# A change to a kernel

A Trainium2 kernel in Tile. Each change is traced through the code before it is run; then its result is given, and at the end why.

## The inputs

From the reference program:

~~~python
D_MODEL = 1024
BATCH = 1
SEQ = 1024
DEPTH = 1
GRID_W = 64
CTX_LEN = 256
D_BRANCH = D_MODEL // 2
NA_HEAD_DIM = 64
NA_HEADS = D_BRANCH // NA_HEAD_DIM
WIN_ROWS = 8
WIN_COLS = 16
Q_COLS = 16
BAND_COLS = min(Q_COLS + WIN_COLS, GRID_W)
SHORT_CONV_W = 3
CONF_CONV_W = 31
N_BRANCH = 3
EPS = 1e-6
NEG_INF = -1e30
A_Q = 0 * D_BRANCH
A_K = 1 * D_BRANCH
A_V = 2 * D_BRANCH
A_Z = 3 * D_BRANCH
B_B = 4 * D_BRANCH
B_C = 5 * D_BRANCH
B_V = 6 * D_BRANCH
B_Z = 7 * D_BRANCH
C_GLU = 8 * D_BRANCH
C_Z = 10 * D_BRANCH
GATES = 11 * D_BRANCH
D_IN = GATES + N_BRANCH * D_MODEL
kernel_name = 'hybrid_na_shortconv_conformer_dit'
_drawn_inputs = setup_inputs
def setup_inputs(seed: int = 0) -> dict:
    key = jax.random.key(seed)
    ks = jax.random.split(key, 20)
    def nrm(k, shape, scale):
        return jax.random.normal(k, shape, jnp.float32) * scale
    return {
        'x': nrm(ks[0], (BATCH, SEQ, D_MODEL), 1.0),
        'c': nrm(ks[1], (BATCH, D_MODEL), 1.0),
        'ctx': nrm(ks[2], (BATCH, CTX_LEN, D_MODEL), 1.0),
        'c_ctx': nrm(ks[3], (D_MODEL,), 1.0),
        'norm_g': 1.0 + nrm(ks[4], (DEPTH, D_MODEL), 0.05),
        'w_ada': nrm(ks[5], (DEPTH, D_MODEL, 3 * D_MODEL), D_MODEL ** -0.5),
        'b_ada': nrm(ks[6], (DEPTH, 3 * D_MODEL), 0.02),
        'w_in': nrm(ks[7], (DEPTH, D_MODEL, D_IN), D_MODEL ** -0.5),
        'q_norm_g': 1.0 + nrm(ks[8], (DEPTH, NA_HEAD_DIM), 0.05),
        'k_norm_g': 1.0 + nrm(ks[9], (DEPTH, NA_HEAD_DIM), 0.05),
        'rpb': nrm(ks[10], (DEPTH, NA_HEADS, 2 * WIN_ROWS - 1, 2 * WIN_COLS - 1), 0.1),
        'conv_short_w': nrm(ks[11], (DEPTH, SHORT_CONV_W, D_BRANCH), SHORT_CONV_W ** -0.5),
        'conv_conf_w': nrm(ks[12], (DEPTH, CONF_CONV_W, D_BRANCH), CONF_CONV_W ** -0.5),
        'conv_conf_b': nrm(ks[13], (DEPTH, D_BRANCH), 0.02),
        'ln_conf_g': 1.0 + nrm(ks[14], (DEPTH, D_BRANCH), 0.05),
        'ln_conf_b': nrm(ks[15], (DEPTH, D_BRANCH), 0.02),
        'w_out_a': nrm(ks[16], (DEPTH, D_BRANCH, D_MODEL), D_BRANCH ** -0.5),
        'w_out_b': nrm(ks[17], (DEPTH, D_BRANCH, D_MODEL), D_BRANCH ** -0.5),
        'w_out_c': nrm(ks[18], (DEPTH, D_BRANCH, D_MODEL), D_BRANCH ** -0.5),
        'w_o': nrm(ks[19], (DEPTH, D_MODEL, D_MODEL), D_MODEL ** -0.5),
    }
def setup_inputs(seed=0):
    import zlib
    import numpy as np
    out = dict(_drawn_inputs(seed))
    spreads = {}
    factors = {'ctx': 3.369,
     'q_norm_g': 8.0,
     'k_norm_g': 8.0,
     'rpb': 49.503,
     'conv_conf_b': 8.0,
     'ln_conf_g': 7.172,
     'ln_conf_b': 27.228}
    for name, (base, spread) in spreads.items():
        noise = np.random.default_rng([zlib.crc32(name.encode()), seed]).standard_normal(out[name].shape)
        drawn = base * np.exp(spread * noise) if base else spread * noise
        out[name] = __import__('jax').numpy.asarray(drawn.astype(out[name].dtype))
    for name, factor in factors.items():
        out[name] = (out[name] * factor).astype(out[name].dtype)
    return out
~~~

## The kernel

This version passes the check below. Parts that the changes do not touch are left out, as marked.

~~~python
from contextlib import ExitStack
import concourse.bass as bass
import concourse.tile as tile
from concourse import mybir
from concourse._compat import with_exitstack
from concourse.masks import make_identity
F32 = mybir.dt.float32
F32R = mybir.dt.float32r
BF16 = mybir.dt.bfloat16
AF = mybir.ActivationFunctionType
ALU = mybir.AluOpType
AX = mybir.AxisListType
PSUM = bass.MemoryType.PSUM
DRAM = bass.MemoryType.DRAM
P = 128
D = 1024
KT = 8
S = 1024
L = 256
EPS = 1e-6
HD = 64
# ... lines 22 to 27 left out
FIRST_COL = (0, 8, 0)
BIAS_AT = (SPAN, 0, SPAN + 256)
SLOTS = 20
WARM = 10
NT = 2
ROWS = 15
# ... lines 34 to 39 stand in the diff
CTX_ROWS = {5: 4, 4: 5, 3: 6, 2: 7, 1: 7, 0: 7}
@with_exitstack
def tile_hybrid(ctx: ExitStack, tc, x, xT, cx, cond, crow, ng, w_ada, b_ada, wqkv, wz,
                wout, wo, qg, kg, rpbs, mask, cs, cf, cfb, lng, lnb, out):
    nc = tc.nc
    pe, act, dve, pool = nc.tensor, nc.scalar, nc.vector, nc.gpsimd
    cst = ctx.enter_context(tc.tile_pool(name="cst", bufs=1))
    hp_pool = ctx.enter_context(tc.tile_pool(name="hT", bufs=1, reuse_waits="tile"))
# ... lines 48 to 51 left out
    wp = wctx.enter_context(tc.tile_pool(name="w", bufs=9, side="right"))
    dram = ctx.enter_context(tc.tile_pool(name="dram", bufs=1, space=DRAM))
    mctx = ExitStack()
    ps_m = mctx.enter_context(tc.tile_pool(name="ps_m", bufs=2, space=PSUM))
# ... lines 56 to 61 left out
    def const(src, shape, name):
        t = cst.tile(shape, F32, name=name)
        nc.sync.dma_start(t, src)
        return t
    def rsqrt_mean(dst, ss, n, k):
        pool.tensor_scalar(out=dst, in0=ss, scalar1=1.0 / n, scalar2=EPS, op0=ALU.mult, op1=ALU.add)
        state["pow"] = pool.tensor_tensor(out=dst, in0=dst, in1=half_neg[:, :k], op=ALU.pow)
    def split_chunk(src, n, lo_eng, raw=None):
        wp = state["wp"]
        if raw is None:
            raw = wp.tile([P, 384], F32, tag="wr", name="wr", bufs=3)
            nc.sync.dma_start(raw[:, :n], src)
        hi = wp.tile([P, 384], F32R, tag="wh", name="wh")
        act.copy(hi[:, :n], raw[:, :n])
# ... lines 76 to 85 stand in the diff
        return parts
    def mm3(ps, terms):
        n = len(terms)
        for i, (ah, al, bh, bl) in enumerate(terms):
            pe.matmul(ps, ah, bh, start=i == 0, stop=False)
            pe.matmul(ps, ah, bl, start=False, stop=False)
            pe.matmul(ps, al, bh, start=False, stop=i == n - 1)
    def qkv_weights(hp):
        return [split_chunk(wqkv[hp, :, k * 384 : (k + 1) * 384], 384, (dve, pool)[k % 2]) for k in range(KT)]
    vd = [dram.tile([S, P], F32, name=f"vd{i}") for i in range(4)]
    yad = [dram.tile([P, S], F32, name=f"yad{i}") for i in range(4)]
    ud = [dram.tile([P, S], F32, name=f"ud{i}") for i in range(4)]
    zad = [dram.tile([P, S], F32, name=f"zad{i}") for i in range(4)]
    zbd = [dram.tile([P, S], F32, name=f"zbd{i}") for i in range(4)]
    ysd = [dram.tile([P, S], F32, name=f"ysd{i}") for i in range(4)]
    zcd = [dram.tile([P, S], F32, name=f"zcd{i}") for i in range(4)]
    cvd = [dram.tile([P, S], F32, name=f"cvd{i}") for i in range(4)]
    gd = [dram.tile([P, S], F32, name=f"gd{i}") for i in range(3 * KT)]
# ... lines 104 to 112 stand in the diff
            if i % 2 == 0:
                yield "bz", i, i + 1
            yield "b_start", i, None
            yield two_gates()
            yield "b_end", i, next(g)
        for i in range(4):
# ... lines 119 to 130 stand in the diff
    def qkv(hp, w=None, cts=None, first=(), mid=None):
        w = w or qkv_weights(hp)
        qT = a1.tile([P, QB, P], F32, tag="qT", name="qT")
        kT = a1.tile([P, 8, P], F32, tag="kT", name="kT")
        kcT = a1.tile([P, L], F32, tag="kcT", name="kcT")
        tms = []
        def image(ts):
            for t in ts:
# ... lines 139 to 141 left out
                else:
                    ps = ps_m.tile([P, 512], F32, tag="m", name="ps")
                    mm3(ps[:, :384], [(hcols(0, k, sl), hcols(1, k, sl), w[k][0], w[k][1]) for k in range(KT)])
                tm = a1.tile([P, 256], F32, tag="tm", name="tm", bufs=5)
                raw = a1.tile([P, 384], F32, tag="raw", name="raw", bufs=3)
                act.copy(raw, ps[:, :384])
                norm(raw[:, :256], tm, 4)
                nc.scalar.dma_start(vd[hp][sl, :], raw[:, 256:])
                tms.append(tm)
                if t % 4 == 3:
# ... lines 152 to 156 left out
                    act.activation(qT[:, :, hf * HD : hf * HD + HD], ps.rearrange("p (j n) -> p j n", j=8), AF.Identity, scale=qg8)
# ... lines 158 to 161 left out
                    act.activation(kT[:, :, hf * HD : hf * HD + HD], ps.rearrange("p (j n) -> p j n", j=8), AF.Identity, scale=kgn)
                    tms.clear()
        def values():
            vb = a1.tile([P, 8, P], F32, tag="vb", name="vb")
            vsrc = vd[hp].rearrange("(r j c) d -> j r c d", r=16, j=8, c=8)
            for j in range(8):
                state["vb"] = nc.sync.dma_start(vb[:, j, :], vsrc[j])
            return vb
        def context():
            if not state["vc"]:
                a1.tile([P, 2 * L], F32R, tag="cht", name="cht", bufs=4)
            state["vc"] = 1
            vc = [a1.tile([P, 2, P], F32R, tag=f"vc{h}", name="vc") for h in range(2)]
            pc = [ps_m.tile([P, 512], F32, tag="m", name="psc"), ps_q.tile([P, 512], F32, tag="q", name="psc")]
# ... lines 176 to 190 left out
            for t in range(2):
                tm = a1.tile([P, 256], F32, tag="tm", name="tmc", bufs=5)
                raw = a1.tile([P, 384], F32, tag="raw", name="rawc", bufs=3)
                act.copy(raw[:, :256], pc[t][:, :256])
                norm(raw[:, :P], tm[:, :P], 2)
                pe.transpose(out=pst_[:, t * P : (t + 1) * P], in_=tm[:, :P], identity=ident)
                raws.append(raw)
            state["kc"] = state["pow"], state["red"], state["sq"]
            act.activation(kcT, pst_[:, :L], AF.Identity, scale=kgn)
            for t, raw in enumerate(raws):
                for h in range(2):
                    hs = slice(h * HD, h * HD + HD)
                    hi, lo = vc[h][:, t, hs], vc[h][:, t, HD - h * HD : P - h * HD]
                    src = raw[:, P + h * HD : P + h * HD + HD]
                    act.copy(hi, src)
                    with tc.issue_after(state["kc"][0].ins):
                        pool.tensor_tensor(out=lo, in0=src, in1=hi.bitcast(F32), op=ALU.subtract)
# ... lines 208 to 212 left out
        else:
            image(range(CTX_AT[hp]))
            vc = context()
            image(range(CTX_AT[hp], 8))
        vb = values()
        state[hp] = (qT, kT, kcT, vb, vc)
    def norm(ps, dst, n):
        sq = a1.tile([P, 256], F32, tag="sqh", name="sqh", bufs=1)
        state["sq"] = act.activation(sq[:, : n * HD], ps, AF.Square)
        ss = cst.tile([P, 4], F32, tag="ssh", name="ssh", bufs=3)
        state["red"] = dve.tensor_reduce(out=ss[:, :n], in_=sq[:, : n * HD].rearrange("p (h d) -> p h d", d=HD), axis=AX.X, op=ALU.add)
        rsqrt_mean(ss[:, :n], ss[:, :n], HD, n)
        dve.tensor_tensor(out=dst.rearrange("p (h d) -> p h d", d=HD), in0=ps.rearrange("p (h d) -> p h d", d=HD),
                          in1=ss[:, :n].rearrange("p (h o) -> p h o", o=1).broadcast_to([P, n, HD]), op=ALU.mult)
    hlf = [[hp_pool.tile([P, 2, 512], F32R, name=f"ha{k}") for k in range(KT)]]
    def hcols(part, k, sl):
        o = sl.start // 512
        return hlf[o][k][:, part, sl.start - o * 512 : sl.stop - o * 512]
    chd = dram.tile([KT, P, 2 * L], F32, name="chd")
    def tmp(name="tmp"):
        return rp.tile([P, 512], F32, tag="tmp", name=name)
    mkd = dram.tile([2, P, MASK_N], F32, name="mkd")
    rpd = dram.tile([8, HD, 16, IMG_W], F32, name="rpd")
    def eight_columns():
        nc.sync.dma_start(mkd.rearrange("w (h c) n -> h w (c n)", c=8), mask.rearrange("h (r w c) n -> (h r) w (c n)", w=2, c=8))
        nc.sync.dma_start(rpd.rearrange("a (r c) k m -> (a r) (c k m)", c=8),
                          rpbs.rearrange("a (r w c) k m -> w (a r) (c k m)", w=2, c=8)[0])
    a1ctx = ExitStack()
    a1 = a1ctx.enter_context(tc.tile_pool(name="a1", bufs=1))
# ... lines 242 to 250 stand in the diff
        for b in range(2):
            ps = bank("gps")
            mm3(ps, [(w[k][0], w[k][1], hcols(0, k, B512[b]), hcols(1, k, B512[b])) for k in range(KT)])
            t = tmp("flt")
            act.activation(t, ps, AF.Tanh, scale=0.5)
            sg.append(t)
        yield
        w = load(wz[CA + i])
        for b in range(2):
            ps = bank("aps")
            mm3(ps, [(w[k][0], w[k][1], hcols(0, k, B512[b]), hcols(1, k, B512[b])) for k in range(KT)])
            dve.scalar_tensor_tensor(out=sg[b], in0=sg[b], scalar=1.0, in1=ps, op0=ALU.add, op1=ALU.mult)
            nc.sync.dma_start(ud[i][:, B512[b]], sg[b])
    with tc.tile_pool(name="st", bufs=1) as st, tc.tile_pool(name="ps_t", bufs=1, space=PSUM) as pst:
        zr = rp.tile([P, 512], F32R, tag="tmp", name="zr")
# ... lines 266 to 278 left out
        def silu_rows(i):
            r = st.tile([P, D], F32, name=("sc", "sc1")[i])
            for h in range(2):
# ... lines 282 to 284 left out
                if i:
                    act.copy(r[:, B512[h]], ps)
                else:
                    dve.tensor_copy(r[:, B512[h]], ps)
# ... lines 289 to 296 left out
        def load_x(src, t, x_):
            nc.sync.dma_start(x_, four(src[t * P : (t + 1) * P, :]))
            return x_
        def normed(xt, eng=dve):
            sq = st.tile([P, 2, 2, 256], BF16, tag="sq", name="sq")
            n = state["x"] = state.get("x", -1) + 1
# ... lines 303 to 305 left out
            if eng is act:
                act.activation(xt, xt, AF.Identity, scale=rs)
            else:
                eng.tensor_scalar(out=xt, in0=xt, scalar1=rs, scalar2=None, op0=ALU.mult)
            return xt
        def modulated(k, tiles, i, hi, lo, on=act, sub=dve):
            n = len(tiles) * P
            pt = pst.tile([P, 512], F32, tag="t", name="xT_ps", bufs=NT)
            for j, xt in enumerate(tiles):
                pe.transpose(out=pt[:, j * P : (j + 1) * P], in_=xt[:, k // 4, k % 4 // 2, k % 2 * P : k % 2 * P + P], identity=ident)
            a, b = A_t[:, k, i : i + 1], B_t[:, k, i : i + 1]
            act.activation(hi, pt[:, :n], AF.Identity, bias=b, scale=a)
            xh = st.tile([P, 512], F32, tag="xh", name="xh", bufs=3)
            if on is act:
                act.activation(xh[:, :n], pt[:, :n], AF.Identity, bias=b, scale=a)
            else:
                dve.tensor_scalar(out=xh[:, :n], in0=pt[:, :n], scalar1=a, scalar2=b, op0=ALU.mult, op1=ALU.add)
            sub.tensor_tensor(out=lo, in0=xh[:, :n], in1=hi.bitcast(F32), op=ALU.subtract)
# ... lines 324 to 329 left out
        wa = [load_w_ada(0)]
        scx = silu_rows(1)
        first = [ps_m.tile([P, 512], F32, tag="m", name="ps") for t in range(2)]
# ... lines 333 to 336 left out
        def image_ada(k):
            junk = st.tile([P, 2, 2, 256], BF16, tag="junk", name="junk", bufs=1)
            da = small[:, 20 + 2 * k : 22 + 2 * k]
            for j in range(2):
                dve.scalar_tensor_tensor(out=junk, in0=wa[k][j], scalar=1.0, in1=sc, op0=ALU.mult, op1=ALU.mult,
                                         accum_out=da[:, j : j + 1])
            dve.tensor_scalar(out=A_t[:, k, 0:1], in0=da[:, 0:1], scalar1=b1[:, k : k + 1], scalar2=ng_t[:, k : k + 1], op0=ALU.add, op1=ALU.mult)
            state["ada"] = dve.tensor_scalar(out=B_t[:, k, 0:1], in0=da[:, 1:2], scalar1=b_t[:, k : k + 1], scalar2=None, op0=ALU.add)
        def ctx_ada(i):
            k, j = i // 2, i % 2
            junk = st.tile([P, 2, 2, 256], BF16, tag="junk", name="junk", bufs=1)
            dve.scalar_tensor_tensor(out=junk, in0=wa[k][j], scalar=1.0, in1=scx, op0=ALU.mult, op1=ALU.mult, accum_out=dx[:, k, j : j + 1])
# ... lines 349 to 359 left out
        def load_rows(src, quarters=None):
# ... lines 361 to 364 left out
            for o in range(4):
                raw = wp.tile([P, 384], F32, tag="wr", name="wr", bufs=3)
# ... lines 367 to 371 left out
        def second(k):
# ... lines 373 to 375 left out
        for k in range(KT):
            raw = tmp("wraw")[:, :384]
# ... lines 378 to 401 left out
        late = [i ^ 1 for i in range(2 * KT) if i ^ 1 not in CTX_ROWS]
# ... lines 403 to 439 left out
    with tc.tile_pool(name="at", bufs=1, reuse_waits="tile") as at, \
            tc.tile_pool(name="ps_s", bufs=1, space=PSUM) as ps_s, \
            tc.tile_pool(name="ps_p", bufs=2, space=PSUM) as ps_p:
        mk = at.tile([P, 768], BF16, name="mk")
        o = 0
        for src, j, w, _ in KINDS:
# ... lines 446 to 462 left out
        def stacks(hp, h):
            qT, kT, kcT, vb, vc = state[hp]
            hs = slice(h * HD, h * HD + HD)
# ... lines 466 to 471 left out
            act.copy(qd[hs], qT[hs])
            act.copy(qd[os], qT[hs])
            dve.tensor_tensor(out=ql[hs], in0=qT[hs], in1=qd[hs].bitcast(F32), op=ALU.subtract)
            act.copy(kc[hs], kcT[hs])
            dve.tensor_tensor(out=kc[os], in0=kcT[hs], in1=kc[hs].bitcast(F32), op=ALU.subtract)
            act.copy(ks[hs], kT[hs])
            dve.tensor_tensor(out=ks[os], in0=kT[hs], in1=ks[hs].bitcast(F32), op=ALU.subtract)
            act.copy(vs[:, :, hs], vb[:, :, hs])
            pool.tensor_tensor(out=vs[:, :, os], in0=vb[:, :, hs], in1=vs[:, :, hs].bitcast(F32), op=ALU.subtract)
            return qd, ql, ks, kc, vs, vc[h]
        def bias_of(head):
            t = biases[head % 2]
            for r0 in (0, 6):
# ... lines 485 to 487 left out
                for hf in range(2):
                    hs = slice(hf * HD, hf * HD + HD)
                    o = 0
                    for (_, j, _, to), m in zip(KINDS, FIRST_COL):
                        dst = t[hs, to : to + j * P].rearrange("p (j r c) -> p j r c", j=j, r=16)[:, :, 4 * hf + r0 : 4 * hf + r0 + 6]
                        mv = mk[hs, o : o + j * 96].rearrange("p (j r c) -> p j r c", j=j, r=12)[:, :, r0 : r0 + 6]
                        iv = img[hs, :, m : m + 8 * j].rearrange("p r (j c) -> p j r c", j=j)
                        pool.tensor_tensor(out=dst, in0=mv, in1=iv, op=ALU.subtract)
# ... lines 496 to 499 left out
        def scores(b0, qd, ql, ks, kc, bias):
# ... lines 501 to 507 left out
            for i in range(2):
# ... lines 509 to 518 left out
                e = act.activation(pc, sc[:, i], AF.Exp, bias=mn[:, 2 + i : 3 + i], scale=-1.0, accum_out=mn[:, 4 + 2 * i : 5 + 2 * i])
                act.activation(pl, pl, AF.Exp, bias=mn[:, 2 + i : 3 + i], scale=-1.0, accum_out=mn[:, 5 + 2 * i : 6 + 2 * i])
                pts.append((pt, n))
            state.setdefault("exp", e)
            dve.tensor_reduce(out=mn[:, 0:2], in_=mn[:, 4:8].rearrange("p (i a) -> p i a", a=2), axis=AX.X, op=ALU.add)
            dve.reciprocal(out=mn[:, 0:2], in_=mn[:, 0:2])
            for i, (pt, n) in enumerate(pts):
                dve.tensor_scalar(out=pt[:, SPAN - n :], in0=pt[:, SPAN - n :], scalar1=mn[:, i : i + 1], scalar2=None, op0=ALU.mult)
            return pts
        def turned(srcs, hi, lo, dims):
            pp = ps_p.tile([P, 512], F32, tag="pp", name="pp")
            for c, src in enumerate(srcs):
                pe.transpose(out=pp[:, c * P : c * P + P], in_=src, identity=ident)
            v = pp[:, : len(srcs) * P].rearrange("p (c n) -> p c n", c=dims)
            act.copy(hi, v)
            dve.tensor_tensor(out=lo, in0=v, in1=hi.bitcast(F32), op=ALU.subtract)
        def attend(hp):
            ya = at.tile([P, 16, 64], F32, tag="ya", name="ya", bufs=1)
            for h in range(2):
                bias = bias_of(2 * hp + h)
                with tc.issue_after(state["exp"].ins) if hp == 0 and h else ExitStack():
                    qd, ql, ks, kc, vs, vc = stacks(hp, h)
                hs = slice(h * HD, h * HD + HD)
                os = slice(HD - h * HD, P - h * HD)
                for half in range(2):
                    q0, k0 = 4 * half, 3 * half
                    py = ps_s.tile([P, 512], F32, tag="py", name="py")
                    sent = []
                    def weigh(w, s0, s1, o, last=False):
                        for part in phl:
                            state["py"] = pe.matmul(py[:, o * P : (o + s1 - s0) * P], w, part[:, s0:s1].rearrange("p s n -> p (s n)"),
                                                    start=not sent, stop=last and part is phl[1], skip_group_check=True)
                            sent.append(1)
                    def keys(j):
                        a, b = max(q0, j - 1), min(q0 + 4, j + 2)
                        s0 = 2 * (j - k0) + a - q0
                        weigh(vs[:, j], s0, s0 + b - a, a - q0)
                    done = k0
                    for b0 in (q0, q0 + 2):
                        pts = scores(b0, qd, ql, ks, kc, bias)
                        for i, (pt, n) in enumerate(pts):
                            b = b0 + i
                            j0, j1 = near(b)
                            s0 = 2 * (j0 - k0) + b - q0
# ... lines 563 to 566 left out
                        turned([pt[:, SPAN + t * P : SPAN + t * P + P] for t in range(2) for pt, _ in pts], *view, 2)
                        upto = k0 + 5 if b0 > q0 else b0 + 1
                        while done < upto:
                            keys(done)
                            done += 1
                    for t in range(2):
                        weigh(vc[:, t, :], 12 + 4 * t, 16 + 4 * t, 0, t == 1)
                    to = ya[hs, :, 32 * half : 32 * half + 32].rearrange("p r (b c) -> p b r c", b=4)
                    yv = py.rearrange("p (b r c) -> p b r c", b=4, r=16)
                    act.copy(to, yv[os])
                    state["ya"] = dve.tensor_tensor(out=to, in0=yv[hs], in1=to, op=ALU.add)
            nc.sync.dma_start(yad[hp], ya.rearrange("p r c -> p (r c)"))
        def quarter_bank():
            state["qb"] = state.get("qb", 0) + 1
            if state["qb"] % 3 == 0:
                return ps_q.tile([P, 512], F32, tag="q", name="qps")
            return ps_m.tile([P, 512], F32, tag="m", name="qps")
        def quarter_part(part, n, w, ps):
            for k in range(4 * part, 4 * part + 4):
                wh, wl = w[k]
                bh, bl = hcols(0, k, B512[0]), hcols(1, k, B512[0])
                pe.matmul(ps, wh, bh, start=k == 0, stop=False, skip_group_check=True)
                pe.matmul(ps, wh, bl, start=False, stop=False, skip_group_check=True)
                pe.matmul(ps, wl, bh, start=False, stop=k % 4 == 3, skip_group_check=True)
            kind, i, _ = plan[n]
            t = tmp("quarter")
            if part == 0:
                p1d[n] = dst = dram.tile([P, 512], F32, name=f"p1d{n}")
                act.copy(t, ps)
            elif kind == "gate":
                dst = gd[i][:, B512[0]]
                act.activation(t, ps, AF.Tanh, scale=0.5)
            else:
                c11d[n] = dst = dram.tile([P, 512], F32, name=f"c11d{n}")
                act.copy(t, ps)
            nc.sync.dma_start(dst, t)
        def first_quarters(ns):
            begun = None
            for n in (*ns, None):
                new = None
                if n is not None:
                    new = n, load_w(wz[lead(n)], KT, pool), quarter_bank()
                    quarter_part(0, *new)
# ... lines 610 to 615 stand in the diff
                pool.tensor_tensor(out=t, in0=hlf[o][k][:, 0].bitcast(F32), in1=hlf[o][k][:, 1].bitcast(F32), op=ALU.add)
                return t
            def less(i, a, b):
                pool.tensor_tensor(out=b, in0=a, in1=b, op=ALU.subtract)
                nc.sync.dma_start(td[i][j], b)
            t1, b12 = whole(0, j), whole(1, j)
            less(0, b12, t1)
            b22 = whole(1, 4 + j)
            less(2, b22, b12)
            less(1, b22, t1)
            b21 = whole(0, 4 + j)
            less(3, b21, t1)
        with tc.issue_after(state["kc"][0].ins), tc.issue_after(state["kc"][1].ins), tc.issue_after(state["kc"][2].ins):
            attend(0)
        for hp in range(4):
            if hp:
                attend(hp)
            if hp < 3:
                qkv(hp + 1, w1 if hp == 0 else None)
# ... lines 635 to 652 stand in the diff
    sp = sctx.enter_context(tc.tile_pool(name="sp", bufs=1, reuse_waits="tile"))
    cf_t = const(cf, [P, 4, 31], "cf_t")
    cfb_t = const(cfb, [P, 4], "cfb_t")
    cs_t = const(cs, [P, 4, 3], "cs_t")
    pool.tensor_scalar(out=cf_t, in0=cf_t, scalar1=0.5, scalar2=None, op0=ALU.mult)
    def s512(name, tag="s", bufs=5, dt=F32):
        return sp.tile([P, 512], dt, tag=tag, name=name, bufs=bufs)
    def split(hi, lo, src, eng):
        act.copy(hi, src)
        eng.tensor_tensor(out=lo, in0=src, in1=hi.bitcast(F32), op=ALU.subtract)
    def sub(eng, dst, a, b):
        eng.tensor_tensor(out=dst, in0=a, in1=b, op=ALU.subtract)
    def pair(t):
        return t[:, 0], t[:, 1]
    B11 = [pair(hlf[0][j]) for j in range(4)]
    B21 = [pair(hlf[0][4 + j]) for j in range(4)]
    B22 = [pair(hlf[1][4 + j]) for j in range(4)]
    T = [[pair(tp.tile([P, 2, 512], F32R, tag=f"T{i}", name=f"T{i}", bufs=4)) for j in range(4)] for i in (1, 2, 3)]
    T4 = [pair(hlf[1][j]) for j in range(4)]
    def load_t(blocks, i):
        for j in range(4):
            hi, lo = blocks[j]
            nc.sync.dma_start(lo.bitcast(F32), td[i][j])
            split(hi, lo, lo.bitcast(F32), dve)
# ... lines 677 to 683 stand in the diff
    early_s = [s512("s1"), s512("s2")]
# ... lines 685 to 691 stand in the diff
        first_quarters(ahead_of[-BEHIND:])
    mctx.close()
    wctx.close()
    gctx = ExitStack()
    wq = ctx.enter_context(tc.tile_pool(name="wq", bufs=1, side="right", reuse_waits="tile"))
    pctx = gctx
    ps_g = gctx.enter_context(tc.tile_pool(name="ps_g", bufs=5, space=PSUM, reuse_waits="tile"))
    ps_h = gctx.enter_context(tc.tile_pool(name="ps_h", bufs=1, space=PSUM, reuse_waits="tile"))
    ps_c = gctx.enter_context(tc.tile_pool(name="ps_c", bufs=1, space=PSUM, reuse_waits="tile"))
    def desk(name):
        return ps_h.tile([P, 512], F32, tag="h", name=name)
    def bank(name):
# ... lines 704 to 710 stand in the diff
            u = sp.tile([P, 1056], F32, tag="upad", name="upad", bufs=2)
            pool.memset(u[:, 0:15], 0.0)
            pool.memset(u[:, 1039:1056], 0.0)
            nc.sync.dma_start(u[:, 15:1039], ud[i])
            acc = ps_c.tile([P, S], F32, tag="cv", name="cv")
            for j in range(31):
                src = u[:, j : j + S]
                if j == 0:
                    dve.tensor_scalar(out=acc, in0=src, scalar1=cf_t[:, i, 0:1], scalar2=None, op0=ALU.mult)
                else:
                    dve.scalar_tensor_tensor(out=acc, in0=src, scalar=cf_t[:, i, j : j + 1], in1=acc, op0=ALU.mult, op1=ALU.add)
                yield
            for b in range(2):
                y = ev("cvo")
                act.activation(y, acc[:, B512[b]], AF.Identity, bias=cfb_t[:, i : i + 1])
                nc.sync.dma_start(cvd[i][:, B512[b]], y)
    conv = conv_steps()
    def conv_step(n):
        for _ in range(n):
            next(conv, None)
    def wsplit(src, eng):
        hi = wq.tile([P, 512], F32R, tag="wh", name="wh", bufs=8)
        lo = wq.tile([P, 512], F32R, tag="wl", name="wl", bufs=8)
        split(hi, lo, src, eng)
        return hi, lo
    def product(ps, w, blocks, first, last):
        for j in range(4):
            ks = slice(j * P, j * P + P)
            wh, wl = w[0][:, ks], w[1][:, ks]
            bh, bl = blocks[j]
            pe.matmul(ps, wh, bh, start=first and j == 0, stop=False, skip_group_check=True)
            pe.matmul(ps, wh, bl, start=False, stop=False, skip_group_check=True)
            pe.matmul(ps, wl, bh, start=False, stop=last and j == 3, skip_group_check=True)
    def add(ps, t, name):
        o = tmp(name)
        dve.tensor_tensor(out=o, in0=ps, in1=t, op=ALU.add)
        return o
    def ev(name):
        return sp.tile([P, 512], F32, tag="ev", name=name, bufs=4)
    def raw_rows():
        state["wr"] = state.get("wr", 0) + 1
# ... lines 752 to 764 stand in the diff
        a11, a12, a21, a22 = raw
        if sums:
            s1, s2 = sums
        else:
            s1, s2 = s512("s1"), s512("s2")
            pool.tensor_tensor(out=s1, in0=a21, in1=a22, op=ALU.add)
# ... lines 771 to 809 stand in the diff
        w4 = wsplit(s4, dve)
# ... lines 811 to 820 stand in the diff
    def of(kind, name, dt=F32R):
        tag = homes[kind][turn[kind] % len(homes[kind])]
        turn[kind] += 1
        if tag[0] == "T":
            return tp.tile([P, S], dt, tag=tag, name=name, bufs=4)
        return hp_pool.tile([P, S], dt, tag=tag, name=name)
    def loaded_y(i, name):
        hi, lo = of("yb", name), of("yb", name)
        nc.sync.dma_start(lo.bitcast(F32), ysd[i])
        for b in range(2):
            split(hi[:, B512[b]], lo[:, B512[b]], lo[:, B512[b]].bitcast(F32), dve)
        return hi, lo
    def a_load(i):
        hi, lo = (of(("ya1", "ya0")[i // 2], "ya") for _ in range(2))
        nc.sync.dma_start(hi.bitcast(F32), yad[i])
        nc.sync.dma_start(lo.bitcast(F32), zad[i])
        return hi, lo
    def a_result(hi, lo):
        for b in range(2):
            sl = B512[b]
            t = tmp("yz")
            pool.tensor_tensor(out=t, in0=hi[:, sl].bitcast(F32), in1=lo[:, sl].bitcast(F32), op=ALU.mult)
            split(hi[:, sl], lo[:, sl], t, pool)
            yield
    yb_s, cv, wnext = [], [], {}
    def w_raw(br, dm):
        r = wq.tile([P, D], F32, tag="wr", name="wro", bufs=3)
        for n in range(2):
            nc.sync.dma_start(r[:, B512[n]], wout[br, dm + n])
        for n in range(2):
            wnext[br, dm + n] = r[:, B512[n]]
    def cut(w):
        return [(w[0][:, k * P : k * P + P], w[1][:, k * P : k * P + P]) for k in range(w[0].shape[-1] // P)]
    def w_merge(br, dm):
# ... lines 855 to 857 left out
        if not isinstance(w, list):
            w = cut(wsplit(w, dve if dm % 2 else pool))
            wnext[br, dm] = w
        return w
    def last_two(cts, uses):
        raw, sums = [], []
        for n, (ct0, ct1) in enumerate(cts):
            r = []
            for ct in (ct0, ct1):
                t = sp.tile([P, S], F32, tag="y", name="wry", bufs=2) if n else wq.tile([P, D], F32, tag="wr", name="wr", bufs=3)
                nc.sync.dma_start(t, wz[ct])
                r += [t[:, :512], t[:, 512:]]
            raw.append(r)
        two = range(2)
        def s_(n, a, b, op, name):
            t = s512(name)
            pool.tensor_tensor(out=t, in0=a, in1=b, op=op)
            return t
        x, y, z, d, a = ([None] * 2 for _ in range(5))
        s1 = [s_(n, raw[n][2], raw[n][3], ALU.add, "s1") for n in two]
        for n in two:
            c = bank("gc")
            product(c, wsplit(s1[n], pool), T[0], True, True)
            x[n] = ev("px")
            act.copy(x[n], c)
        s2 = [s_(n, s1[n], raw[n][0], ALU.subtract, "s2") for n in two]
        for n in two:
            f = bank("gf")
            product(f, wsplit(s2[n], pool), T[1], True, True)
            y[n] = ev("py")
            act.copy(y[n], f)
            dve.tensor_tensor(out=x[n], in0=f, in1=x[n], op=ALU.add)
        yb_s.extend(loaded_y(i, "yb") for i in range(4))
        s3 = [s_(n, raw[n][0], raw[n][2], ALU.subtract, "s3") for n in two]
        for n in two:
            d[n] = bank("gd")
            product(d[n], wsplit(s3[n], pool), T[2], True, True)
            z[n] = add(d[n], x[n], "pz")
        for n in two:
            product(d[n], wsplit(raw[n][3], pool), T4, False, True)
            dve.tensor_tensor(out=y[n], in0=d[n], in1=y[n], op=ALU.add)
        for n in two:
            a[n] = bank("ga")
            product(a[n], wsplit(raw[n][0], pool), B11, True, True)
# ... lines 902 to 909 left out
        s4 = [s_(n, raw[n][1], s2[n], ALU.subtract, "s4") for n in two]
        w_merge(1, 0)
        w_merge(1, 1)
        for n in two:
            product(a[n], wsplit(raw[n][1], pool), B21, False, True)
            uses[n][0](0, a[n])
        for n in two:
            e = bank("ge")
            product(e, wsplit(s4[n], dve), B22, True, True)
# ... lines 919 to 921 left out
    def run(*args, **kw):
        g = group(*args, **kw)
        last = open_.pop() if open_ else iter(())
        next(g)
        next(last, None)
        next(g)
        next(last, None)
        next(g)
        open_.append(g)
    def gate_out(i):
        def use(b, t):
            o = tmp("gate")
            act.activation(o, t, AF.Tanh, scale=0.5)
            nc.sync.dma_start(gd[i][:, B512[b]], o)
        return use
    def silu_out(dst):
        def use(b, t):
            o = tmp("silu")
            act.activation(o, t, AF.Silu)
            nc.sync.dma_start(dst[:, B512[b]], o)
        return use
    def b_start(n, i):
        u = sp.tile([P, 1026], F32, tag="bu", name="bu", bufs=1)
        pool.memset(u[:, 0:1], 0.0)
# ... lines 946 to 962 stand in the diff
        for j in (1, 2):
            dve.scalar_tensor_tensor(out=y, in0=u[:, j : j + S], scalar=cs_t[:, i, j : j + 1], in1=y, op0=ALU.mult, op1=ALU.add)
# ... lines 965 to 987 stand in the diff
    rest = last_gates
    last_two([(GT + rest[0], GT + rest[1]), (GT + rest[2], GT + rest[3])],
             [(gate_out(rest[0]), gate_out(rest[1])), (gate_out(rest[2]), gate_out(rest[3]))])
    pctx.close()
    sctx.close()
# ... lines 993 to 1002 left out
    act.copy(onesr, ones)
    def loaded(src, name, t=None):
        t = big(name) if t is None else t
        nc.sync.dma_start(t, src)
        return t
    mt = [None] * KT
    M11, M21, M22, MT1, MT2, MT3, MT4, t4 = ([None] * 4 for _ in range(8))
    def halves(t):
        return t[:, :512], t[:, 512:]
    def part(blocks, j, kind, src):
        blocks[j] = halves(of(kind, "mb"))
        split(*blocks[j], src, dve)
    def merge(br, ys, beside=lambda dm, b: None):
        for dm in range(KT):
            w = w_merge(br, dm)
            gs = loaded(gd[br * KT + dm], "gs")
            if br == 1:
                mt[dm] = of("mt", "mt", F32)
            for b in range(2):
                sl = B512[b]
                ps = ps_x.tile([P, 512], F32, tag="x", name="ops") if dm or br != 1 else ps_l.tile([P, 512], F32, tag="l", name="ops")
                mm3(ps, [(w[k][0], w[k][1], ys[k][0][:, sl], ys[k][1][:, sl]) for k in range(4)])
                if br == 1:
                    dve.scalar_tensor_tensor(out=mt[dm][:, sl], in0=gs[:, sl], scalar=1.0, in1=ps, op0=ALU.add, op1=ALU.mult)
                else:
                    dve.scalar_tensor_tensor(out=ps, in0=gs[:, sl], scalar=1.0, in1=ps, op0=ALU.add, op1=ALU.mult)
# ... lines 1029 to 1033 left out
    def blocks(dm, b, ps):
        j = dm % 4
        t1, m12 = halves(mt[j])
        if b == 0:
            first_half[dm] = ps
            part((M11, M21)[dm // 4], j, ("ya0", "cv")[dm // 4], ps)
            if dm < 4:
                act.copy(t1, ps)
            return
        ps0 = first_half[dm]
        if dm < 4:
            act.copy(m12, ps)
            sub(dve, ps0, ps, t1)
            part(MT1, j, "ya1", ps0)
            act.copy(t1, ps0)
        else:
            M22[j] = halves(hp_pool.tile([P, S], F32R, tag=f"ha{dm}", name="mb"))
            split(*M22[j], ps, dve)
            sub(dve, m12, ps, m12)
            sub(dve, ps, ps, t1)
            act.copy(t1, ps)
            t4[j] = tmp("t4")
            sub(dve, t4[j], ps0, t1)
    yc_s = []
    ya_s = []
    gate = cst.tile([P, KT], F32, name="gate")
    def ltmp(name):
        return bp.tile([P, 512], F32, tag="ltmp", name=name, bufs=2)
    def col_sums(src_fn, res):
        for b in range(2):
            ps = ps_l.tile([P, 512], F32, tag="l", name="sums")
# ... lines 1065 to 1068 left out
            for i in range(4):
# ... lines 1070 to 1076 left out
                yield
            total(*ready.pop(0))
            res.append(ps)
    def square(i, b):
        t = ltmp("sq")
        act.activation(t, cv[i][:, B512[b]], AF.Square)
        return t
    def norm_steps():
        sums = []
        yield from col_sums(lambda i, b: cv[i][:, B512[b]], sums)
        for b in range(2):
            for i in range(4):
                dve.scalar_tensor_tensor(out=cv[i][:, B512[b]], in0=sums[b], scalar=-1.0 / 512, in1=cv[i][:, B512[b]], op0=ALU.mult, op1=ALU.add)
                yield
        sums = []
        yield from col_sums(square, sums)
# ... lines 1093 to 1102 left out
        for _ in range(3):
# ... lines 1104 to 1111 left out
        for _ in range(4):
# ... lines 1113 to 1155 left out
        for _ in range(3 if dm > 1 else 0):
# ... lines 1157 to 1160 left out
        for _ in range(2):
# ... lines 1162 to 1164 left out
    for _ in steps:
        pass
    for _ in gsteps:
# ... lines 1168 to 1187 left out
            r = wq.tile([P, D], F32, tag="wr", name="wrf", bufs=3)
# ... lines 1189 to 1195 left out
    held = [None] * 4
    def fin_first(n):
        a11, a12, a21, a22 = w_rows(n)
        a = fin_bank("fa")
        product(a, wsplit(a11, pool), M11, True, True)
        p1, v = held[n] = halves(big("pv"))
        state["fin"] = act.copy(p1, a)
        s1 = w_sum("s1", a21, a22, ALU.add)
# ... lines 1204 to 1212 left out
    def fin_rest(n):
        p1, v = held[n]
        a11, a12, a21, a22 = w_rows(n)
# ... lines 1216 to 1218 left out
        s1 = w_sum("s1", a21, a22, ALU.add)
        s2 = w_sum("s2", s1, a11, ALU.subtract)
        s4 = w_sum("s4", a12, s2, ALU.subtract)
        def corner():
            e = fin_bank("fe")
            product(e, wsplit(s4, dve), M22, True, True)
            return e
# ... lines 1226 to 1236 left out
        s3 = w_sum("s3", a11, a21, ALU.subtract)
# ... lines 1238 to 1319 left out
~~~

## The check

Each version is built for the chip and then run in the instruction-level simulator with its race detector on. The run must end, and the outputs must be finite and agree with the reference within bounds. A version can fail by a data race, a semaphore race, a deadlock, NaN or inf, wrong values, a read of memory that it has not written, or a refusal by the build. The simulator fills memory that was never written with NaN and refuses most reads of bytes that still belong to an earlier tile. Tile gives a tile its slot at its first write; tiles of one tag take their slots in the order in which the code first writes them, while other ready work may be reordered; a deadlock over slots is found when the kernel is built.

## Change 1, to the kernel above

~~~diff
--- before.py
+++ after.py
@@ -34,6 +34,9 @@
 LAG = 3
 EARLY = 6
 BEHIND = 4
+P4_FROM = 9
+P4_N = 14
+CONV = 1
 RAW1 = 6
 GATED = 6
 CTX_AT = (8, 3, 3, 3)
@@ -76,10 +79,10 @@
         lo = wp.tile([P, 384], F32R, tag="wl", name="wl")
         lo_eng.tensor_tensor(out=lo[:, :n], in0=raw[:, :n], in1=hi[:, :n].bitcast(F32), op=ALU.subtract)
         return hi, lo
-    def load_w(src, kts, lo_eng):
+    def load_w(src, kts, lo_eng, step=3):
         parts = []
-        for k0 in range(0, kts, 3):
-            n = min(3, kts - k0)
+        for k0 in range(0, kts, step):
+            n = min(step, kts - k0)
             hi, lo = split_chunk(src[:, k0 * P : (k0 + n) * P], n * P, lo_eng)
             for i in range(n):
                 parts.append((hi[:, i * P : (i + 1) * P], lo[:, i * P : (i + 1) * P]))
@@ -104,9 +107,11 @@
     td = [[dram.tile([P, 512], F32, name=f"td{i}{j}") for j in range(4)] for i in range(4)]
     ZA, BG, CG, BV, BZ, CA, CGL, CZ, GT = 0, 4, 8, 12, 16, 20, 24, 28, 32
     B512 = [slice(0, 512), slice(512, 1024)]
-    p1d, c11d = {}, {}
+    p1d, c11d, p4d = {}, {}, {}
     gate_no = [KT + k for k in range(KT)] + list(range(KT)) + [2 * KT + k for k in range(KT)]
     def pairs():
+        for i in (1, 2, 3):
+            yield "glu", i, None
         g = iter(gate_no)
         two_gates = lambda: ("gate", next(g), next(g))
         for i in range(4):
@@ -119,12 +124,16 @@
             yield ("cz", i, i + 1) if i % 2 == 0 else ("za", i - 1, i)
             yield two_gates()
     plan = list(pairs())
-    whole_groups = (0, 10)
-    ahead_of = [n for n in range(len(plan)) if n not in whole_groups]
+    ahead_of = list(range(len(plan)))
+    with_p4 = ahead_of[P4_FROM : P4_FROM + P4_N]
     last_gates = gate_no[20:]
+    def tiles_of(n):
+        kind, i, j = plan[n]
+        second = {"glu": CGL + i, "b_start": BV + i, "b_end": GT + (j or 0)}
+        return lead(n), second[kind] if kind in second else lead(n) - i + j
     def lead(n):
         kind, i, _ = plan[n]
-        return {"bz": BZ, "b_start": CG, "gate": GT, "b_end": BG, "cz": CZ, "za": ZA}[kind] + i
+        return {"glu": CA, "bz": BZ, "b_start": CG, "gate": GT, "b_end": BG, "cz": CZ, "za": ZA}[kind] + i
     state = {"wp": wp}
     qg8 = cst.tile([P, 1], F32, name="qg8")
     kgn = cst.tile([P, 1], F32, name="kgn")
@@ -242,9 +251,6 @@
     A_t = cst.tile([P, KT, 2], F32, name="A_t")
     state["vc"] = 0
     B_t = cst.tile([P, KT, 2], F32, name="B_t")
-    def glu(i):
-        for _ in glu_steps(i, lambda src: load_w(src, KT, pool), lambda name: ps_m.tile([P, 512], F32, tag="m", name=name)):
-            pass
     def glu_steps(i, load, bank):
         sg = []
         w = load(wz[CGL + i])
@@ -610,6 +616,14 @@
                 if begun:
                     quarter_part(1, *begun)
                 begun = new
+        def fourth_product(n):
+            w = load_w(wz[tiles_of(n)[1]][:, 512:], 4, pool, 2)
+            ps = quarter_bank()
+            mm3(ps, [(*w[k], hcols(0, k, B512[1]), hcols(1, k, B512[1])) for k in range(4)])
+            t = tmp("p4")
+            p4d[n] = dst = dram.tile([P, 512], F32, name=f"p4d{n}")
+            act.copy(t, ps)
+            nc.sync.dma_start(dst, t)
         def h_sums(j):
             def whole(o, k):
                 t = tmp("hsum")
@@ -635,18 +649,19 @@
             if hp < 3:
                 for j in ((), (0,), (1,))[hp]:
                     h_sums(j)
-                glu(hp + 1)
-        cuts = (0,2,5,8, len(ahead_of) - BEHIND)
-        for step, (n0, n1) in enumerate(zip(cuts, cuts[1:])):
+                first_quarters(ahead_of[4 * hp : 4 * hp + 4])
+        for n0, n1, j in ((12, 14, 2), (14, 17, 3)):
             first_quarters(ahead_of[n0:n1])
-            if step < 2:
-                h_sums(step + 2)
-            elif step == 2:
-                for j in range(4):
-                    hi, lo = hcols(0, j, B512[1]), hcols(1, j, B512[1])
-                    nc.sync.dma_start(lo.bitcast(F32), td[3][j])
-                    act.copy(hi, lo.bitcast(F32))
-                    dve.tensor_tensor(out=lo, in0=lo.bitcast(F32), in1=hi.bitcast(F32), op=ALU.subtract)
+            h_sums(j)
+        first_quarters(ahead_of[17:20])
+        for j in range(4):
+            hi, lo = hcols(0, j, B512[1]), hcols(1, j, B512[1])
+            nc.sync.dma_start(lo.bitcast(F32), td[3][j])
+            act.copy(hi, lo.bitcast(F32))
+            dve.tensor_tensor(out=lo, in0=lo.bitcast(F32), in1=hi.bitcast(F32), op=ALU.subtract)
+        for n in with_p4:
+            fourth_product(n)
+        first_quarters(ahead_of[20:-BEHIND])
     a1ctx.close()
     tp = ctx.enter_context(tc.tile_pool(name="tp", bufs=1, reuse_waits="tile"))
     sctx = ExitStack()
@@ -677,7 +692,7 @@
     for i in (1, 0, 2):
         load_t(T[i], i)
     early = []
-    for ct in (BZ, BZ + 1):
+    for ct in tiles_of(0):
         r = sp.tile([P, S], F32, tag="y", name="wry", bufs=2)
         nc.sync.dma_start(r, wz[ct])
         early += [r[:, :512], r[:, 512:]]
@@ -685,7 +700,7 @@
     pool.tensor_tensor(out=early_s[0], in0=early[2], in1=early[3], op=ALU.add)
     sub(pool, early_s[1], early_s[0], early[0])
     ahead = []
-    for src in (early[0], early_s[1]):
+    for src in early_s[::-1]:
         ahead.append([s512(n, "hs", 4, F32R) for n in ("ah", "al")])
         split(*ahead[-1], src, dve)
     with tc.issue_after(state["py"].ins):
@@ -704,7 +719,7 @@
         return ps_g.tile([P, 512], F32, tag="g", name=name)
     for i in range(5):
         opened = bank("opened")
-        if i in (2, 3):
+        if i != 1:
             pe.matmul(opened, B11[0][0][:, :P], B11[0][0], start=True, stop=True, skip_group_check=True)
     def conv_steps():
         for i in range(4):
@@ -752,13 +767,15 @@
         if state["wr"] % 4 == 0:
             return sp.tile([P, D], F32, tag="wrs", name="wrs")
         return wq.tile([P, D], F32, tag="wr", name="wr", bufs=3)
-    def group(ct0, ct1, use0, use1, raw=None, sums=None, wa=None, wf=None, n=None):
+    def group(n, use0, use1, raw=None, sums=None, wf=None, wc=None):
         p1 = s512("p1", "hs", 4)
+        nc.sync.dma_start(p1, p1d[n])
+        if n in p4d:
+            p4 = s512("p4", "hs", 4)
+            nc.sync.dma_start(p4, p4d[n])
         if not raw:
             raw = []
-            if n is not None:
-                nc.sync.dma_start(p1, p1d[n])
-            for ct in (ct0, ct1):
+            for ct in tiles_of(n):
                 r = raw_rows()
                 nc.sync.dma_start(r, wz[ct])
                 raw += [r[:, :512], r[:, 512:]]
@@ -771,39 +788,29 @@
             sub(pool, s2, s1, a11)
         s3 = s512("s3")
         v = bank("gv")
-        if n is None:
-            product(v, wa or wsplit(a11, pool), B11, True, True)
-            act.copy(p1, v)
-        else:
-            act.copy(v, p1)
-            if n in c11d:
-                c11 = tmp("c11")
-                nc.sync.dma_start(c11, c11d[n])
-                use0(0, c11)
-        d = bank("gd")
-        def corner():
-            sub(pool, s3, a11, a21)
-            product(d, wsplit(s3, pool), T[2], True, True)
-        if n is None:
-            corner()
+        act.copy(v, p1)
+        if n in c11d:
+            c11 = tmp("c11")
+            nc.sync.dma_start(c11, c11d[n])
+            use0(0, c11)
         product(v, wf or wsplit(s2, pool), T[1], False, True)
         u2 = ev("u2")
-        act.copy(u2, v)
+        if n in p4d:
+            dve.tensor_tensor(out=u2, in0=v, in1=p4, op=ALU.add)
+        else:
+            act.copy(u2, v)
         yield
-        product(v, wsplit(s1, pool), T[0], False, True)
+        product(v, wc or wsplit(s1, pool), T[0], False, True)
         vs = ev("v")
         act.copy(vs, v)
         yield
-        if n is not None:
-            corner()
+        sub(pool, s3, a11, a21)
+        d = bank("gd")
+        product(d, wsplit(s3, pool), T[2], True, True)
         use1(1, add(d, vs, "c22"))
+        if n in p4d:
+            use1(0, add(d, u2, "c21"))
         conv_step(3)
-        if n is None:
-            a = bank("ga")
-            act.copy(a, p1)
-            product(a, wsplit(a12, pool), B21, False, True)
-            use0(0, a)
-            conv_step(2)
         s4 = desk("s4")
         act.copy(s4, a12)
         sub(dve, s4, s4, s2)
@@ -811,10 +818,12 @@
         yield
         product(v, w4, B22, False, True)
         use0(1, v)
+        conv_step(CONV)
         yield
-        product(d, wsplit(a22, pool), T4, False, True)
-        use1(0, add(d, u2, "c21"))
-        conv_step(3)
+        if n not in p4d:
+            product(d, wsplit(a22, pool), T4, False, True)
+            use1(0, add(d, u2, "c21"))
+            conv_step(3)
     homes = {"mt": [f"ha{i}" for i in range(KT)], "cv": [f"hb{i}" for i in range(4)], "ya0": [f"hb{i}" for i in range(4, 8)],
              "ya1": ["T3"], "yb": ["T1"] * 4 + ["T2"] * 4}
     turn = dict.fromkeys(homes, 0)
@@ -946,17 +955,28 @@
         pool.memset(u[:, 1025:1026], 0.0)
         held = {}
         def meet(b, t):
-            if b == 0 and b not in held and n not in c11d:
-                c = tmp("c11")
-                act.copy(c, t)
-                t = c
             if b in held:
                 (dve if b else pool).tensor_tensor(out=u[:, 1 + b * 512 : 513 + b * 512], in0=t, in1=held[b], op=ALU.mult)
             held[b] = t
-        run(CG + i, BV + i, meet, meet, n=ahead_n(n))
+        run(n, meet, meet)
         return u
-    def ahead_n(n):
-        return n if n in p1d else None
+    def glu_outs(i):
+        held = {}
+        def a_use(b, t):
+            held[b] = t
+            if b:
+                dve.scalar_tensor_tensor(out=held["g"], in0=held["g"], scalar=1.0, in1=t, op0=ALU.add, op1=ALU.mult)
+                nc.sync.dma_start(ud[i][:, B512[1]], held["g"])
+        def g_use(b, t):
+            if b:
+                held["g"] = t
+                act.activation(t, t, AF.Tanh, scale=0.5)
+                return
+            o = desk("tanh")
+            act.activation(o, t, AF.Tanh, scale=0.5)
+            dve.scalar_tensor_tensor(out=held[0], in0=o, scalar=1.0, in1=held[0], op0=ALU.add, op1=ALU.mult)
+            nc.sync.dma_start(ud[i][:, B512[0]], held[0])
+        return a_use, g_use
     def b_end(n, i, g, u):
         y = sp.tile([P, S], F32, tag="y", name="by", bufs=2)
         act.activation(y, u[:, 0:S], AF.Identity, scale=cs_t[:, i, 0:1])
@@ -965,23 +985,22 @@
         def last(b, t):
             z = ev("zb")
             nc.sync.dma_start(z, zbd[i][:, B512[b]])
-            (dve if b or n not in c11d else pool).tensor_tensor(out=z, in0=t, in1=z, op=ALU.mult)
+            (dve if b else pool).tensor_tensor(out=z, in0=t, in1=z, op=ALU.mult)
             pool.tensor_tensor(out=z, in0=z, in1=y[:, B512[b]], op=ALU.mult)
             nc.sync.dma_start(ysd[i][:, B512[b]], z)
-        run(BG + i, GT + g, last, gate_out(g), n=ahead_n(n))
+        run(n, last, gate_out(g))
     for n, (kind, i, j) in enumerate(plan):
-        kw = {"n": ahead_n(n)}
-        if kind == "b_start":
+        if kind == "glu":
+            run(n, *glu_outs(i), **({} if n else dict(raw=early, sums=early_s, wf=ahead[0], wc=ahead[1])))
+        elif kind == "b_start":
             u = b_start(n, i)
         elif kind == "b_end":
             b_end(n, i, j, u)
         elif kind == "gate":
-            run(GT + i, GT + j, gate_out(i), gate_out(j), **kw)
+            run(n, gate_out(i), gate_out(j))
         else:
-            ct, dst = {"bz": (BZ, zbd), "za": (ZA, zad), "cz": (CZ, zcd)}[kind]
-            if n == 0:
-                kw.update(raw=early, sums=early_s, wa=ahead[0], wf=ahead[1])
-            run(ct + i, ct + j, silu_out(dst[i]), silu_out(dst[j]), **kw)
+            dst = {"bz": zbd, "za": zad, "cz": zcd}[kind]
+            run(n, silu_out(dst[i]), silu_out(dst[j]))
     for _ in open_.pop():
         pass
     conv_step(200)
~~~

### Trace

1. The diff, hunk by hunk.
 - Constants `P4_FROM = 9`, `P4_N = 14`, `CONV = 1`.
 - `load_w` gains `step=3`, which sets the chunk width of tags `wr`, `wh`, `wl`.
 - `p4d` is added. `pairs()` yields three `glu` entries first. `whole_groups` goes, and `ahead_of` covers the whole plan. `with_p4`, `tiles_of` and `lead` are added or extended.
 - `glu` is removed; `glu_steps` stays.
 - `fourth_product(n)` is added: a bank from `quarter_bank`, a `tmp`, and DRAM `p4d[n]`.
 - The attention loop calls `first_quarters` in place of `glu`. The tail cuts are rewritten, with T4 loaded into `hlf[1][0..3]` before the fourth products.
 - `early` takes `tiles_of(0)`. `ahead` holds splits of `early_s[::-1]`, tag `hs`, bufs 4.
 - The `opened` matmuls now run for i = 0, 2, 3, 4.
 - `group` takes `n`, always loads `p1` (tag `hs`), loads `p4` (tag `hs`) when present, and always seeds `v` from `p1`.
 - `glu_outs` is added, and `b_start`, `b_end` and the dispatch loop change to `run(n, ...)`.

2. Plan and indices. The first loop of `pairs` gives 2 `bz` + 4×3 = 14 entries, the second 4×2 = 8, so 22 before and 25 now. The old `ahead_of` had 20 entries. The new slices are 0–3, 4–7, 8–11, 12–13, 14–16, 17–19, 20, and `[-4:]` = 21–24, so each n is begun exactly once. Gates consumed are 4×3 + 4×2 = 20, which agrees with `gate_no[20:]`. `tiles_of(0)` is `(CA + 1, CGL + 1)`. For `bz`, `lead(n) - i + j` is BZ + j. This closes.

3. Does every `p1d[n]` exist before `group` reads it? `quarter_part(0, ...)` writes `p1d[n]` for every n of `first_quarters`. The last four come in the `issue_after(state["py"].ins)` block, ahead of the dispatch loop. `c11d[n]` exists for non-gate leads; gate leads go straight to `gd`. Closed.

4. `fourth_product`: `with_p4` is 9..22. The weights are columns 512: of the second tile, which is a22. The moving operand is `hcols(·, k, B512[1])`, k = 0..3, which is `hlf[1][k]`. The loop just above loaded T4 there from `td[3]`, and `h_sums(3)`, after slice 14–16, completed `td[3]`. `T4 = [pair(hlf[1][j]) ...]` names the same tiles. With `step=2` there are two chunks of 256 columns, giving four parts. For n in `p4d`, `u2 = v + p4`, and c21 is `d + u2`, which is the old p1 + s2·T2 + a22·T4 + s3·T3. `vs` is taken from `v`, which does not carry p4. The arithmetic closes. For n = 20, 21 and 22 the first quarters come later, and p4 does not depend on them.

5. Do the first and second quarters still see original data? The quarter products read only `hlf[0]` (`B512[0]`), while T4 overwrites `hlf[1][0..3]`. The `glu_steps` reads of `hlf[1]` for i = 1..3 are gone from this loop. Any other user of the removed `glu` would lie in omitted lines, which cannot be judged.

6. PSUM seeding. `act.copy(v, p1)` followed by a matmul without start needs set bits; the Trainium skill's PSUM page says ScalarE writes neither set nor clear them. Bank requests run v0, d0, v1, d1, v2, d2, v3. If the five banks are taken in turn and the unwritten tile for i = 1 counts as one, v0, v1 and v2 land on 0, 2 and 4; d0 on 1 starts with `True`, opening it for v3. The opened set {0, 2, 3, 4} covers that count. If the unwritten tile for i = 1 claims no slot, the fifth bank's bits depend on earlier matmuls, which are not all printed. No fault is shown here.

7. `glu_outs`. The order is `a_use(0, c11)`, `g_use(1, c22)`, `a_use(1, v)`, `g_use(0, c21)`. `held["g"]` is set in the third phase, before `a_use(1)` in the fourth. `a_use(1)` has one PSUM input (`v`); the `desk` tanh case also has one (`o`). The earlier `s4` in the single `h` bank is consumed by `wsplit` in phase three, before tanh takes the bank in phase five. Closed.

8. Which tiles hold tag `hs` when group 0 starts? The lines are `for src in early_s[::-1]:` and `ahead.append([s512(n, "hs", 4, F32R) for n in ("ah", "al")])`. Two trips with two tiles each make four tiles:
 - trip 0: hi and lo of s2 = `ahead[0]`;
 - trip 1: hi and lo of s1 = `ahead[1]`.
 `split` writes all four (`act.copy(hi, src)`, then the subtract into `lo`) before the dispatch loop. With bufs 4, all four slots are taken.

9. Who reads these four? For n = 0 the dispatch passes `wf=ahead[0], wc=ahead[1]`. The readers are `product(v, wf or ..., T[1], False, True)` in phase one and `product(v, wc or ..., T[0], False, True)` in phase two. No other printed line reads them. A slot of `ahead[0]` is therefore released only after the first product, and one of `ahead[1]` only after the second.

10. What does group 0 write first under `hs`? `p1 = s512("p1", "hs", 4)` and then `nc.sync.dma_start(p1, p1d[n])`. That DMA is the first write of a fifth `hs` tile, so it needs one of the four slots.

11. Can the first product run before `p1` has its slot? Between them stands `act.copy(v, p1)`. It reads `p1`, so it waits for the DMA. The product accumulates into the same `v` with `first=False`, so it waits for the copy. The cycle is:
 - the DMA into `p1` waits for a slot from `ahead[0]` or `ahead[1]`;
 - those wait for `product(v, wf)` and `product(v, wc)`;
 - the first waits for `act.copy(v, p1)`, and the second follows it on the same `v`;
 - the copy waits for the DMA into `p1`.
 Reordering does not help, because every edge is a data or slot dependence.

12. Did the earlier version have the same pressure, and how did it close? With n None for group 0 there was no DMA into `p1`. Its first write was `act.copy(p1, v)`, after `product(v, wa or ..., B11, True, True)`, which consumed `ahead[0]`. `wa` had no later use, so two slots came free before `p1` needed one. The change removes exactly that: `wa` is gone, and `p1` is written before any consumer of `ahead`.

13. Could an extra slot exist? `s512` passes `bufs=4` for every `hs` request (`ah`, `al`, `p1`, `p4`), and `p4` is not requested for n = 0, which is outside 9..22. Five tiles must live together in four slots. The suspicion stands.

14. Later groups, briefly: `p1` and `p4` of two overlapping groups make at most four `hs` tiles, and `p1` dies at the seed copy, so the tag would suffice after group 0. Only the start is blocked.

15. Weighing. Indices, the fourth product, operand legality and the glu closures hold on the printed lines. The bits of the fifth bank are a lesser open point that scheduling would never reach. The `hs` cycle is certain on every schedule, and slot deadlocks are found while the kernel is built. The forecast is a deadlock at build: group 0's `p1` waits for an `hs` slot held by the four `ahead` tiles, whose consumers wait for `p1`.

Verdict before the run: it deadlocks (chance of passing: 4 in 100).

### Result

The version deadlocked.

~~~text
DeadlockException: Deadlock detected!
Tile ya_9827 (needed by I-9829, InstDMACopy from kernel.py::844) is waiting for a slot of tag 'hb4' of pool 'hT' (bufs=1); all of that tag's slots are held by hb4_656.
Tile bu_7319 (needed by I-7320, InstMemset from kernel.py::954) is waiting for a slot of tag 'bu' (without tag= or offset=, a tile's tag is its name) of pool 'sp' (bufs=1); all of that tag's slots are held by bu_6933.
Tile wrs_6940 (needed by I-6941, InstDMACopy from kernel.py::780) is waiting for a slot of tag 'wrs' (without tag= or offset=, a tile's tag is its name) of pool 'sp' (bufs=1); all of that tag's slots are held by wrs_6688.
Tile ya_9788 (needed by I-9790, InstDMACopy from kernel.py::844) is waiting for a slot of tag 'T3' of pool 'tp' (bufs=4); all of that tag's slots are held by T3_6209, T3_6210, T3_6211, T3_6212.
Tile ya_9845 (needed by I-9847, InstDMACopy from kernel.py::844) is waiting for a slot of tag 'hb6' of pool 'hT' (bufs=1); all of that tag's slots are held by hb6_698.
Tile p1_6491 (needed by I-6492, InstDMACopy from kernel.py::772) is waiting for a slot of tag 'hs' of pool 'sp' (bufs=4); all of that tag's slots are held by ah_6257, ah_6261, al_6258, al_6262.
Tile upad_8474 (needed by I-8475, InstMemset from kernel.py::727) is waiting for a slot of tag 'upad' (without tag= or offset=, a tile's tag is its name) of pool 'sp' (bufs=2); all of that tag's slots are held by upad_7107, upad_7670.
Tile wr_6808 (needed by I-6809, InstDMACopy from kernel.py::780) is waiting for a slot of tag 'wr' (without tag= or offset=, a tile's tag is its name) of pool 'wq' (bufs=3); all of that tag's slots are held by wr_6564, wr_6566, wr_6686.
If the tiles on a line above must be live at the same time, raise bufs= for their tag or give some of them another tag.
  line 1336, in kernel: nc = build(ins)
  line 1329, in build: with tile.TileContext(nc, schedule_with_timeline_sim=True) as tc:
~~~

## Trying a fix

Steps 8 to 12 found this fault. The `hs` line of the message has `p1_6491` (DMA I-6492) waiting while `ah_6257`, `al_6258`, `ah_6261` and `al_6262` hold all four slots. A repair can give group 0's `p1` a slot outside these; tag `ev` is free then and has the same shape.

~~~diff
--- before.py
+++ after.py
@@ -769,5 +769,5 @@
         return wq.tile([P, D], F32, tag="wr", name="wr", bufs=3)
     def group(n, use0, use1, raw=None, sums=None, wf=None, wc=None):
-        p1 = s512("p1", "hs", 4)
+        p1 = ev("p1") if raw else s512("p1", "hs", 4)
         nc.sync.dma_start(p1, p1d[n])
         if n in p4d:
~~~

Group 0 alone passes `raw`. Its `p1` then takes one of four `ev` slots and leaves it after `act.copy(v, p1)`, so the first two products can run and free the `ahead` tiles before group 1 asks for `hs`. Both tags keep their size, so no space is added. The other waits listed look like followers. The risk left is the seed bits of the five `g` banks, and glu lifetimes of tag `tmp`, whose count is not printed. Chance of passing: 80 in 100.

The patched version passed the check.

The pass confirms that a slot outside `hs` for group 0's `p1` breaks the cycle, and that the other listed waits were followers; the patched version was not run on a chip. The patch cures the fault and keeps all of the change. It gives up one of four `ev` slots until `act.copy(v, p1)` has read it. A fifth `hs` slot would also break the cycle, at the cost of space, untested here.

## Why change 1 failed

A tile takes its slot at its first write, and a tag has `bufs` slots; the check's text and the code give this rule. Before the change, in group 0, `product(v, wa or wsplit(a11, pool), B11, True, True)` came before `act.copy(p1, v)`, the first write of `p1`, so two `hs` tiles could be released without waiting for `p1`.

On a chip. The build stops while the instructions are being ordered, so no program exists and nothing reaches a chip.

The trace in hindsight. The runs bear out steps 8 to 12, which decided the forecast. Step 9 says that no other printed line reads the four tiles, but the subtract in `split` reads `hi`; that read comes before the products and frees no slot.

The failing build settled nothing about the seeded banks of step 6 or the `glu` closures of step 7. The patched version ran both and its outputs agreed with the reference, though the pass does not show whether the unwritten `opened` tile claims a slot. Step 5 left other callers of `glu` to omitted lines; the pass brought none to light. The trace claimed no second fault, and none appeared.

To carry over. When a tile's first write moves from after a consumer to a load before it, count the live tiles of its tag at that point, and check whether the holders' readers depend on the new tile.
